# A change to a kernel

A Trainium2 kernel in raw Bass. Each change is traced through the code before it is run; then its result is given, and at the end why.

## The inputs

From the reference program:

~~~python
D_MODEL = 1024
BATCH = 1
SEQ = 512
DEPTH = 2
DEC_BATCH = 8
DEC_SEQ = 1
PAST_LEN = 1024
PAGE_SIZE = 128
HEAD_DIM = 64
N_FOX_HEADS = 8
N_RET_HEADS = 8
FOX_WIDTH = N_FOX_HEADS * HEAD_DIM
RET_WIDTH = N_RET_HEADS * HEAD_DIM
EVEN_IN = 3 * FOX_WIDTH + N_FOX_HEADS + 4 * RET_WIDTH
CONV_WIDTH = 3
D_FF = 2816
Q_BLOCK = 128
RET_CHUNK = 128
RET_ANGLE_BASE = 10000.0
N_EVEN = (DEPTH + 1) // 2
N_ODD = DEPTH // 2
N_MOD = 9
DEEPNORM_ALPHA = (2.0 * DEPTH) ** 0.25
DEEPNORM_BETA = (8.0 * DEPTH) ** -0.25
LN_EPS = 1e-5
GN_EPS = 1e-6
kernel_name = "fox_retnet_shortconv_macaron_deepnorm_adaln_step"
_drawn_inputs = setup_inputs
def setup_inputs(seed: int = 0) -> dict:
    key = jax.random.key(seed)
    k = jax.random.split(key, 24)
    def nrm(kk, shape, scale):
        return jax.random.normal(kk, shape, jnp.float32) * scale
    n_pages = PAST_LEN // PAGE_SIZE
    used = DEC_BATCH * n_pages
    n_phys = used + max(1, used // 4)
    page_table = jax.random.permutation(k[0], n_phys)[:used].reshape(DEC_BATCH, n_pages).astype(jnp.int32)
    d = D_MODEL
    return {
        "x_prompt": nrm(k[1], (BATCH, SEQ, d), 1.0),
        "x_sample": nrm(k[2], (DEC_BATCH, DEC_SEQ, d), 1.0),
        "cache_k": nrm(k[3], (N_EVEN, n_phys, PAGE_SIZE, N_FOX_HEADS, HEAD_DIM), 1.0),
        "cache_v": nrm(k[4], (N_EVEN, n_phys, PAGE_SIZE, N_FOX_HEADS, HEAD_DIM), 1.0),
        "cache_logf": jax.nn.log_sigmoid(3.0 + nrm(k[5], (N_EVEN, n_phys, PAGE_SIZE, N_FOX_HEADS), 1.0)),
        "state_ret": nrm(k[6], (N_EVEN, DEC_BATCH, N_RET_HEADS, HEAD_DIM, HEAD_DIM), 0.5),
        "state_conv": nrm(k[7], (N_ODD, DEC_BATCH, CONV_WIDTH - 1, d), 1.0),
        "page_table": page_table,
        "c_prompt": nrm(k[8], (BATCH, d), 1.0),
        "c_sample": nrm(k[9], (DEC_BATCH, d), 1.0),
        "w_ada": nrm(k[10], (DEPTH, d, N_MOD * d), 0.5 * d ** -0.5),
        "b_ada": nrm(k[11], (DEPTH, N_MOD * d), 0.01),
        "w_ffn_in": nrm(k[12], (DEPTH, 2, d, 2 * D_FF), d ** -0.5),
        "w_ffn_out": nrm(k[13], (DEPTH, 2, D_FF, d), DEEPNORM_BETA * D_FF ** -0.5),
        "ln_g": 1.0 + nrm(k[14], (DEPTH, 3, d), 0.01),
        "ln_b": nrm(k[15], (DEPTH, 3, d), 0.01),
        "w_in_even": nrm(k[16], (N_EVEN, d, EVEN_IN), d ** -0.5),
        "b_forget": 3.0 + nrm(k[17], (N_EVEN, N_FOX_HEADS), 0.5),
        "w_out_even": nrm(k[18], (N_EVEN, d, d), DEEPNORM_BETA * d ** -0.5),
        "w_in_odd": nrm(k[19], (N_ODD, d, 3 * d), d ** -0.5),
        "conv_w": nrm(k[20], (N_ODD, CONV_WIDTH, d), CONV_WIDTH ** -0.5),
        "w_out_odd": nrm(k[21], (N_ODD, d, d), DEEPNORM_BETA * d ** -0.5),
    }
def setup_inputs(seed=0):
    import zlib
    import numpy as np
    out = dict(_drawn_inputs(seed))
    spreads = {}
    factors = {'cache_k': 3.452, 'cache_logf': 23.76}
    for name, (base, spread) in spreads.items():
        noise = np.random.default_rng([zlib.crc32(name.encode()), seed]).standard_normal(out[name].shape)
        drawn = base * np.exp(spread * noise) if base else spread * noise
        out[name] = __import__('jax').numpy.asarray(drawn.astype(out[name].dtype))
    for name, factor in factors.items():
        out[name] = (out[name] * factor).astype(out[name].dtype)
    return out
~~~

## The kernel

This version passes the check below. Parts that the changes do not touch are left out, as marked.

~~~python
import concourse.bass as bass
from concourse import mybir
from contextlib import ExitStack
import numpy as np
D = 1024
KT = D // 128
SEQ = 512
NS = 8
HP, HS = SEQ // 2, NS // 2
HT = HP + HS
NTOK = SEQ + NS
DFF = 2816
FT = DFF // 128
FH = FT // 2
NSUB = 6
MT = 3 * KT
# ... lines 17 to 29 left out
NADA = 3
ADA_W = 256
GROUPS = MT * 128 // ADA_W
GATE_GROUP = 2 * D // ADA_W
PIECES = {2: ((0, 1), (2,), (3, 4), (5,)), 1: ((0, 1, 2), (3, 4, 5))}
FFN = (0, 2, 3, 5)
EVEN, ODD = 1, 4
# ... lines 37 to 44 left out
def host_tables():
# ... lines 46 to 49 left out
    sel = np.zeros((128, 8, 128), f)
    for r in range(8):
        sel[r, r, :] = 1
    delta = np.zeros((128, 8, 8), f)
# ... lines 54 to 57 left out
    for m in range(4):
        gdec[:64, m] = np.exp(lg[2 * m])
        gdec[64:, m] = np.exp(lg[2 * m + 1])
    tail = np.zeros((128, 4, 8), f)
    for j in range(4):
        for h in range(8):
            tail[:, j, h] = np.exp((f(SEQ - 1.0) - (128 * j + p).astype(f)) * lg[h])
    heads = np.zeros((128, 544), f)
    for m in range(4):
        heads[:64, m * 8 + 2 * m] = heads[64:, m * 8 + 2 * m + 1] = 1.0 / HD
        heads[2 * m, 32 + m * 128:32 + m * 128 + 64] = heads[2 * m + 1, 32 + m * 128 + 64:32 + m * 128 + 128] = 1
    bd = np.zeros((128, 128), f)
# ... lines 70 to 79 stand in the diff
    causal = np.where(p[None, :] <= p[:, None], f(0), f(-1e30)).astype(f)
    perm = np.zeros((128, 128), f)
    for d in range(128):
        perm[d, (d + 32) % 64 + 64 * (d // 64)] = 1
    inv = (f(1.0) / (f(10000.0) ** np.linspace(0.0, 1.0, 32, dtype=f))).astype(f)
    pos = np.concatenate([np.arange(SEQ), np.full(NS, NPG * PAGE)]).astype(f)
    ang = (pos[:, None] * inv[None, :]).astype(f).T
    cos = np.tile(np.cos(ang), (4, 1)).astype(f)
    sin = np.concatenate([-np.sin(ang), np.sin(ang)] * 2, axis=0).astype(f)
    even = np.concatenate([tri, strict, causal, perm, cos, sin], axis=1)
    decay = np.zeros((NH, 128, SEQ), f)
# ... lines 91 to 94 left out
def build_step(nc, a, out, last=NSUB):
# ... lines 96 to 103 left out
    with ctx:
        top = [(nc.sbuf_base + 31) // 32 * 32]
        def region(size):
            at = top[0]
# ... lines 108 to 110 left out
        def put(name, shape, dt, at):
            return nc.alloc_sbuf_tensor_at(name, shape, dt, offset=at)
        def new(name, shape, dt=F32):
            size = 4
            for s in shape[1:]:
                size *= s
            return put(name, shape, dt, region(size))
        def sem(name):
            return ctx.enter_context(nc.semaphore(name))
        x = new("x", [128, KT, 2, HT])
        R_H = region(2 * 4 * KT * NTOK)
        h_hi = put("h_hi", [128, KT, 2, HT], F32R, R_H)
        h_lo = put("h_lo", [128, KT, 2, HT], F32R, R_H + 4 * KT * NTOK)
        R_HID = region(2 * 4 * FT * NTOK)
        hid_hi = put("hid_hi", [128, FT, 2, HT], F32R, R_HID)
        hid_lo = put("hid_lo", [128, FT, 2, HT], F32R, R_HID + 4 * FT * NTOK)
        raw = new("raw", [128, 2, FH, 128])
        w_hi = new("w_hi", [128, 2, FH, 128], F32R)
# ... lines 129 to 138 stand in the diff
        p_rows = put("p_rows", [128, 4, 128], F32, R_H + 16384)
        s_rows = put("s_rows", [NS, D], F32, R_H + 16384 + 2048)
        ada_first = put("ada_first", [128, 4, KT, 512], F32, R_HID + 4 * KT * NTOK)
        ada_fifth = put("ada_fifth", [128, KT, 512], F32, R_ADA)
        h32 = put("h32", [128, KT, 2, HT], F32, R_HID)
        y_rows = put("y_rows", [128, 4, D], F32, R_HID)
        ys_rows = put("ys_rows", [NS, D], F32, R_HID + 16384)
# ... lines 146 to 154 left out
        res = new("res", [128, 1710])
        ident, ones, mean_w = res[:, 0:128], res[:, 128:256], res[:, 256:384]
        lane, gdec = res[:, 384:385], res[:, 385:389]
        tail = res[:, 389:421].rearrange("p (j h) -> p j h", j=4)
# ... lines 159 to 170 stand in the diff
        samp_t = new("samp_t", [128, KT, 8])
        eps_ln = new("eps_ln", [128, 1])
        LN_G, LN_B, CONV_W, C_AT = 144, 192, 256, 280
        QF, KF, VF, QR, KR, VR, GR = range(0, 28, 4)
        proj = put("proj", [128, 28, NTOK], F32, R_HID)
        R_TOK = R_HID + 28 * 4 * NTOK
        kf_tok, vf_tok, vr_tok, kr_tok = (put(t, [128, 4, FOXW], F32, R_TOK + 8192 * u)
                                          for u, t in enumerate(("kf_tok", "vf_tok", "vr_tok", "kr_tok")))
# ... lines 179 to 238 left out
        ps = ctx.enter_context(nc.psum_tensor("ps", [128, 8, 512], F32))
# ... lines 240 to 248 left out
        cond_ready = sem("cond_ready")
# ... lines 250 to 255 left out
        ada_full = [sem(f"ada_full{k}") for k in range(NADA)]
        ada_used = sem("ada_used")
# ... lines 258 to 280 left out
        h32_done = sem("h32_done")
        h32_samp = sem("h32_samp")
        samp_mod = sem("samp_mod")
# ... lines 284 to 291 stand in the diff
        y_t = sem("y_t")
        y_copied = sem("y_copied")
        stored = sem("stored")
        named = {}
        def ev(name):
            if name not in named:
                named[name] = sem(name)
            return named[name]
# ... lines 300 to 306 left out
        def store(eng, dst, src):
            eng.dma_start(dst, src).then_inc(stored, 16)
# ... lines 309 to 314 left out
        def is_first(i):
            return isinstance(i, int) and i == 0
# ... lines 317 to 333 left out
        def ada_view(n):
            return w_view(a["w_ada"][n // 3])[:, :, (n % 3) * MT * 128:(n % 3 + 1) * MT * 128]
        def first_ada(g):
            return ada_fifth[:, :, :] if g == 4 else ada_first[:, g % 5]
        def centre(eng, n, part):
            eng.wait_ge(mean_ready, n + 1)
            for t in range(*((0, CENTRE), (CENTRE, KT if n + 1 == last else KT - 1))[part]):
# ... lines 341 to 352 stand in the diff
            pool.wait_ge(mod_steps, mod_steps_before(n) + (5 if n else 2))
            if n == 0:
                pool.wait_ge(x_copied, KT + 1)
# ... lines 356 to 366 left out
        def _(sp):
            def chunk(c, k, src, kt):
                if not (isinstance(c, int) and c < 2):
                    sp.wait_ge(chunk_cut, c - 1)
                sp.dma_start(raw[:, k, 0:kt, :], src).then_inc(raw_full[k], 16)
            def pieces(n, i, pieces_now):
# ... lines 373 to 379 stand in the diff
                                 ).then_inc(ada_full[q % NADA], 16)
            def even_loads(chunk):
                c0 = chunks_before(EVEN)
                for k in range(2):
                    chunk(c0 + k, k, even_in[:, :, k * 128:(k + 1) * 128], KT)
# ... lines 385 to 402 left out
                sp.wait_ge(ada_used, MT * 2)
# ... lines 404 to 453 left out
            sp.dma_start(res[:, :], a["t_res"]).then_inc(consts_in, 16)
# ... lines 455 to 464 left out
            def first(g):
                sp.dma_start(first_ada(g), ada_view(0)[:, :, g * 512:(g + 1) * 512]).then_inc(first_full[g], 16)
# ... lines 467 to 477 left out
            for n in range(last):
# ... lines 479 to 514 left out
                if n == ODD:
                    sp.wait_ge(ev("tail_rows_ready"), 2)
# ... lines 517 to 531 left out
        def _(pool):
            def even_pool():
                pool.wait_ge(chunk_used, chunks_before(EVEN) + 28)
# ... lines 535 to 538 left out
                    pool.wait_ge(ev("later_ready"), NPG - 1 - g)
                    pool.tensor_tensor(later[:, :, g:g + 1], later[:, :, g + 1:g + 2], past[:, :, g + 1:g + 2], ALU.add
                                       ).then_inc(ev("later_ready"), 1)
                pool.wait_ge(ev("tables_in"), 16)
# ... lines 543 to 548 stand in the diff
                pool.wait_ge(hi_cut, c + 1)
                pool.tensor_tensor(w_lo[:, k, 0:kt, :], raw[:, k, 0:kt, :], w_hi[:, k, 0:kt, :].bitcast(F32),
                                   ALU.subtract).then_inc(chunk_cut, 1)
            for n in range(last):
                for second in (False, True):
# ... lines 554 to 558 left out
                    if second:
                        if n == EVEN:
                            for m in range(4):
                                pool.wait_ge(ev("hn_sq_done"), m + 1)
                                pool.wait_ge(ev("gate_silu"), m + 1)
                                pool.tensor_tensor(proj[:, VR + m], proj[:, VR + m], proj[:, GR + m], ALU.mult
                                                   ).then_inc(ev("hn_gated"), 1)
                        per_tile = count // KT
                        def second_body(i):
# ... lines 568 to 575 stand in the diff
                        if n:
                            centre(pool, n - 1, 1)
                        modulate_samples(pool, n)
                        with pool.Fori(1, count // 2) as i:
                            body(i)
                        if n == EVEN:
                            even_pool()
            centre(pool, last - 1, 1)
        @block.tensor
        def _(pe):
            def product(c, k, q, kt, hi, lo, kt0=0, start=True, stop=True, between=None):
                pe.wait_ge(chunk_cut, c + 1)
                for t in range(kt):
                    if between:
                        between(t)
                    for step, (w, v) in enumerate(((w_hi, hi), (w_hi, lo), (w_lo, hi))):
# ... lines 592 to 594 left out
                                           stop=stop and t == kt - 1 and step == 2)
                mm.then_inc(chunk_used, 1)
            def turn_group(n, g):
# ... lines 598 to 618 stand in the diff
                pe.wait_ge(chunk_cut, c + 2)
                for u in range(KT + LAG):
                    for k, t, q in ((0, u, q0), (1, u - LAG, q1)):
# ... lines 622 to 625 left out
                        for step, (w, v) in enumerate(((w_hi, h_hi), (w_hi, h_lo), (w_lo, h_hi))):
# ... lines 627 to 635 left out
            for k, r in ((0, 128), (1, 112), (2, 96), (3, 128)):
                mm = pe.transpose(ps[:, 0, k * 128:k * 128 + r], p_rows[0:r, k, :], ident[0:r, 0:r])
            mm.then_inc(params_t, 1)
# ... lines 639 to 645 stand in the diff
            def first_turned(g):
                pe.wait_ge(rows_copied, g + 1)
                for q in range(4 * g, 4 * g + 4):
                    pe.transpose(ps[:, 6 if g < 4 else 7, q * 9:q * 9 + 9],
                                 ada_rows[:, g % 4, (q % 4) * 128:(q % 4) * 128 + 128], ident[0:9, 0:9]).then_inc(ada_used, 1)
            pe.wait_ge(cond_ready, 1)
# ... lines 652 to 688 left out
            def even_pe():
# ... lines 690 to 695 left out
                pe.wait_ge(mod_steps, mod_steps_before(EVEN + 1))
# ... lines 697 to 801 left out
                def score(h, j):
                    r, m = slice(64 * (h % 2), 64 * (h % 2) + 64), h // 2
                    if j == 0:
                        if h:
                            pe.wait_ge(ev("bias_done"), 4 * h)
                        pe.matmul(ps[:, 6, :], sel[:, h, :], c_heads[:, :], start=True, stop=True).then_inc(ev("c_spread"), 1)
# ... lines 808 to 810 left out
                    if j < 4:
                        pe.matmul(ps[:, u % 2, 0:(j + 1) * 128], proj[r, QF + m, j * 128:(j + 1) * 128],
                                  proj[r, KF + m, 0:(j + 1) * 128], start=True, stop=True).then_inc(ev("scores_done"), 1)
                    else:
                        k = j - 4
                        pe.matmul(ps[:, u % 2, 0:SEQ - k * 128], proj[r, KR + m, k * 128:(k + 1) * 128],
                                  proj[r, QR + m, k * 128:SEQ], start=True, stop=True).then_inc(ev("scores_done"), 1)
# ... lines 818 to 920 left out
            for n in range(last):
                if n in FFN:
# ... lines 923 to 943 left out
                    def body(i):
                        for j in range(2):
                            for k in range(2):
                                if k == 0 and not (n == 0 and is_first(i)):
                                    pe.wait_ge(drained, 2 * (KT * n + i * 2 + j - 1))
                                now = PIECES[2][2 * j + k] if n + 1 < last else ()
# ... lines 950 to 958 left out
                else:
                    if n == EVEN:
                        even_pe()
                        hi, lo = h_hi, h_lo
                    else:
                        odd_pe()
                        hi, lo = mix_hi, mix_lo
                    def body(i):
                        for k in range(2):
                            pe.wait_ge(drained, 2 * (KT * n + i * 2 + k - 1))
                            now = PIECES[1][k] if n + 1 < last else ()
# ... lines 970 to 993 left out
        def _(act):
# ... lines 995 to 1013 left out
            def modulate_act(n):
                m = n % 2
                act.wait_ge(mod_steps, mod_steps_before(n) + (5 if n else 2))
                for t in range(KT):
# ... lines 1018 to 1023 left out
                    act.activation(h_hi[:, t], h32[:, t], ACT.Identity).then_inc(h_hi_done, 1)
            def cut(c, k, kt):
# ... lines 1026 to 1028 left out
                act.activation(w_hi[:, k, 0:kt, :], raw[:, k, 0:kt, :], ACT.Identity).then_inc(hi_cut, 1)
            def even_act():
                c0 = chunks_before(EVEN)
                def body(i, more=True):
                    for k in range(2):
# ... lines 1034 to 1039 left out
                        act.activation(tile[:, 0:SEQ].rearrange("p (h c) -> p h c", h=2), ps[:, 2 * k:2 * k + 2, 0:HP],
                                       ACT.Identity).then_inc(ev("copied"), 1)
                        act.activation(tile[:, SEQ:NTOK].rearrange("p (h c) -> p h c", h=2), ps[:, 2 * k:2 * k + 2, HP:HT],
                                       ACT.Identity).then_inc(ev("copied"), 1)
# ... lines 1044 to 1046 left out
                act.activation(fg_hi[:, :, :], w_fg[:, :, :], ACT.Identity).then_inc(ev("fg_cut"), 1)
# ... lines 1048 to 1052 left out
                act.activation(q_s[:, :], ps[0:NS, 4, :], ACT.Identity).then_inc(ev("q_s_ready"), 1)
# ... lines 1054 to 1058 left out
                for b in range(NS):
                    act.wait_ge(ev("q_spread"), b + 1)
                    act.activation(q_all[:, b, :], ps[:, 4 + 2 * (b % 2), :], ACT.Identity).then_inc(ev("q_spread_copied"), 1)
# ... lines 1062 to 1079 left out
                for m in range(4):
                    act.activation(proj[:, GR + m], proj[:, GR + m], ACT.Silu).then_inc(ev("gate_silu"), 1)
                act.wait_ge(ev("c_made"), 1)
                act.activation(c_cols[:, :, :].rearrange("p j h -> p (j h)"), ps[:, 5, 0:4 * NH], ACT.Identity).then_inc(ev("c_copied"), 1)
                act.activation(c_heads[:, :], ps[0:NH, 6, :], ACT.Identity).then_inc(ev("c_copied"), 1)
                for u, rows in enumerate((k_s, v_s, vr_s)):
                    act.wait_ge(ev("s_rows_t"), u + 1)
                    act.activation(rows[:, :], ps[0:NS, 4 + u, :], ACT.Identity).then_inc(ev("tok_copied"), 1)
                act.wait_ge(ev("ret_state_made"), 1)
                for t in range(2):
                    r = slice(64 * t, 64 * t + 64)
                    act.activation(ret_state[r, :, :], ps[r, 7, :].rearrange("p (m c) -> p m c", m=4)[:, :, 64 * t:64 * t + 64],
                                   ACT.Identity).then_inc(ev("ret_state_ready"), 1)
# ... lines 1093 to 1095 left out
                act.activation(sm["new"][:, :], sm["new"][:, :], ACT.Exp).then_inc(ev("s_exp"), 1)
                act.wait_ge(ev("ret_s_made"), 1)
                for t in range(2):
                    r = slice(64 * t, 64 * t + 64)
                    act.activation(proj[r, VR:VR + 4, SEQ:NTOK], ps[r, t, 256:288].rearrange("p (m b) -> p m b", m=4),
                                   ACT.Identity).then_inc(ev("ret_s_copied"), 1)
# ... lines 1102 to 1133 left out
                for m in range(4):
# ... lines 1135 to 1137 left out
                    act.activation(hn_sq[:, m % 2, :], proj[:, VR + m], ACT.Square).then_inc(ev("hn_sq_done"), 1)
# ... lines 1139 to 1142 left out
                for t in range(KT):
                    if t >= 4:
                        act.wait_ge(ev("hn_scaled"), t - 3)
                    act.activation(h_hi[:, t, :, 0:HP], mixed_tile(t)[:, 0:SEQ].rearrange("p (h c) -> p h c", h=2),
                                   ACT.Identity).then_inc(ev("cat_hi"), 1)
                act.wait_ge(ev("fox_s_done"), 1)
                for u, first in enumerate((VF, VR)):
                    act.activation(h_hi[:, 4 * u:4 * u + 4, :, HP:HT],
                                   proj[:, first:first + 4, SEQ:NTOK].rearrange("p t (h c) -> p t h c", h=2),
                                   ACT.Identity).then_inc(ev("cat_hi"), 1)
                for k in range(2):
                    cut(chunks_before(EVEN, True) + k, k, KT)
            def odd_act():
                c0 = chunks_before(ODD)
                def body(i):
                    for j in range(2):
# ... lines 1159 to 1164 left out
                        act.activation(cg[:, :, :], pair(0), ACT.Identity).then_inc(ev("cg_copied"), 1)
                        cut(c0 + i * 6 + q + 4, q % 2, KT)
                        act.wait_ge(ev("conv_steps"), m * 12 + 11)
                        act.activation(mix_hi[:, bass.ds(m, 1)].rearrange("p a h c -> p (a h) c"), mixed[:, j],
                                       ACT.Identity).then_inc(ev("mixed_hi"), 1)
                body(0)
                affine(ODD - 1)
# ... lines 1172 to 1174 left out
                act.activation(tail_rows[:, 0, :], ps[:, 7, 0:128], ACT.Identity).then_inc(ev("tail_rows_ready"), 1)
                act.activation(tail_rows[0:2 * KT, 1, :], ps[0:2 * KT, 7, 128:256], ACT.Identity).then_inc(ev("tail_rows_ready"), 1)
            def second_product(n):
                c0 = chunks_before(n, True)
# ... lines 1179 to 1204 stand in the diff
                        beyond = static and i * 2 * per_tile + u + 2 >= KT * per_tile
                        chunk = None
                        if not beyond or next_kt:
                            chunk = (c0 + i * 2 * per_tile + u + 2, u % 2, next_kt if beyond else kt)
# ... lines 1209 to 1218 stand in the diff
                            if t == KT // 2:
                                act.wait_ge(half_summed, n + 1)
                                act.activation(shift[:, :, :], pair(2), ACT.Identity, scale=2.0).then_inc(shift_ready, 1)
                            squares(n, SQUARES_WITH[t])
# ... lines 1223 to 1237 stand in the diff
            copy_rows(0)
            copy_rows(1)
            for t in range(KT):
                act.wait_ge(x_t, t + 1)
                act.activation(x[:, t, :, 0:HP], ps[:, 2 + t % 2, :].rearrange("p (h c) -> p h c", h=2),
                               ACT.Identity).then_inc(x_copied, 1)
            act.wait_ge(x_t, KT + 1)
            act.activation(x[:, :, :, HP:HT], ps[:, 4, 0:64].rearrange("p (t h c) -> p t h c", t=KT, h=2),
                           ACT.Identity).then_inc(x_copied, 1)
# ... lines 1247 to 1254 left out
            act.wait_ge(ada_used, MT)
            for n in range(last):
                if n - 1 in (EVEN, ODD):
                    act.wait_ge(*((ev("kv_stored"), 32) if n - 1 == EVEN else (ev("tails_stored"), 32)))
                if n in FFN:
                    f0 = FT * ffns_before(n)
                    def body(i, final):
                        for j in range(2):
# ... lines 1263 to 1267 left out
                            act.activation(silu_a[:, j], pair(2 * j), ACT.Silu).then_inc(silu_done, 1)
                            cut(c + 3, 1, kt)
                            act.wait_ge(gate_done, f0 + i * 2 + j + 1)
                            act.activation(hid_hi[:, bass.ds(i * 2 + j, 1)].rearrange("p a h c -> p (a h) c"), gated[:, j], ACT.Identity).then_inc(hid_hi_done, 1)
# ... lines 1272 to 1284 left out
            for j in range(4):
                for g in range(2):
                    act.wait_ge(y_t, 2 * j + g + 1)
                    act.activation(y_rows[:, j, g * 512:(g + 1) * 512], ps[:, 2 + g, :], ACT.Identity).then_inc(y_copied, 1)
            act.wait_ge(y_t, 9)
            act.activation(ys_rows[:, :].rearrange("p (g c) -> p g c", g=2), ps[0:NS, 4:6, :], ACT.Identity).then_inc(y_copied, 1)
        @block.vector
        def _(dve):
            def modulation(n):
# ... lines 1294 to 1296 left out
                else:
                    dve.wait_ge(ada_used, 2 * KT)
# ... lines 1299 to 1309 left out
            def add_bias(n, q0, q1):
                bias = params[:, n * MT + q0:n * MT + q1].unsqueeze(2).to_broadcast([128, q1 - q0, 9])
                bank, at = (6, 9 * q0) if q0 < 2 * KT else (7, ADA_W if n else 9 * q0)
                dve.tensor_tensor(mod[:, n % 2, q0:q1], ps[:, bank, at:at + 9 * (q1 - q0)].rearrange("p (q c) -> p q c", c=9),
                                  bias, ALU.add).then_inc(mod_steps, 1)
            def gate(n):
                if n:
                    dve.wait_ge(ada_turned, GROUPS * n)
                else:
                    dve.wait_ge(ada_used, MT)
# ... lines 1320 to 1322 left out
                dve.tensor_scalar(v, v, (0.5 if n in FFN else 1.0) / ALPHA, None, ALU.mult).then_inc(mod_steps, 1)
# ... lines 1324 to 1334 left out
            def low(n, t):
                dve.wait_ge(h_hi_done, KT * n + t + 1)
                dve.tensor_tensor(h_lo[:, t], h32[:, t], h_hi[:, t].bitcast(F32), ALU.subtract).then_inc(h_lo_done, 1)
# ... lines 1338 to 1360 left out
            def distance(n, t):
# ... lines 1362 to 1364 left out
                elif t == 2:
                    dve.wait_ge(squared, KT * n + 1)
                dve.tensor_tensor(sq[:, t % 2], x[:, t], shift[:, :, :], ALU.subtract).then_inc(shifted, 1)
# ... lines 1368 to 1370 left out
                        dve.wait_ge(sq_added, a0 + t - 2)
                    dve.tensor_tensor(sq_sum[:, :, :], sq_sum[:, :, :], sq[:, (t - 1) % 2], ALU.add
                                      ).then_inc(sq_added, 1)
# ... lines 1374 to 1381 stand in the diff
                if n:
# ... lines 1383 to 1390 stand in the diff
                    residual(n, t // 2, t % 2, t % 2)
                    if t == KT // 2:
                        dve.wait_ge(shift_ready, n + 1)
# ... lines 1394 to 1396 left out
            def norm(n):
                d0 = 3 * n
                dve.wait_ge(mean_ready, n + 1)
                dve.tensor_tensor(shift[:, :, :], mean[:, :, :], shift[:, :, :], ALU.subtract).then_inc(delta_steps, 1)
# ... lines 1401 to 1404 left out
                dve.tensor_tensor(dev, pair(0), shift[:, :, :], ALU.subtract).then_inc(delta_steps, 1)
# ... lines 1406 to 1412 left out
            def then(name, instruction, count=1):
# ... lines 1414 to 1424 left out
            def even_dve():
                dve.wait_ge(ev("fg_cut"), 1)
                dve.tensor_tensor(fg_lo[:, :, :], w_fg[:, :, :], fg_hi[:, :, :].bitcast(F32), ALU.subtract).then_inc(ev("fg_cut"), 1)
# ... lines 1428 to 1442 left out
                for d, v, w in zip(both(logf), both(lf_a), both(lf_b)):
                    dve.tensor_tensor(d, v, w, ALU.subtract).then_inc(ev("logf_ready"), 1)
                dve.wait_ge(ev("logf_ready"), 2)
                dve.tensor_tensor(sm["col"][0:NS, :].rearrange("p (b h) -> p b h", b=NS),
                                  logf[0:NS, 4:5, :].to_broadcast([NS, NS, NH]), delta, ALU.mult).then_inc(ev("lfnd_ready"), 1)
# ... lines 1448 to 1490 left out
                link(dve.tensor_copy(sm["new"][:, :], ps[:, 5, 0:64]))
# ... lines 1492 to 1495 left out
                dve.tensor_tensor(sm["max"][:, :], sm["max"][:, :], sm["new"][:, :], ALU.max).then_inc(ev("s_reduced"), 1)
# ... lines 1497 to 1510 left out
                dve.tensor_tensor(s_pg, s_pg, wide(ps[:, 5, 64:128]), ALU.subtract).then_inc(ev("s_shifted"), 1)
                dve.tensor_tensor(sm["new"][:, :], sm["new"][:, :], ps[:, 5, 64:128], ALU.subtract).then_inc(ev("s_shifted"), 1)
# ... lines 1513 to 1517 left out
                link(dve.tensor_tensor(sm["new"][:, :], sm["new"][:, :], sm["den"][:, :], ALU.mult))
                link(dve.tensor_tensor(s_pg, s_pg, wide(sm["den"][:, :]), ALU.mult))
                rest()
                dve.tensor_tensor(sm["col"][0:NS, :].rearrange("p (b h) -> p b h", b=NS),
                                  sm["new"][0:NS, :].rearrange("p (b h) -> p b h", b=NS), delta, ALU.mult).then_inc(ev("p_samp"), 1)
# ... lines 1523 to 1555 left out
                for h in range(NH):
# ... lines 1557 to 1559 left out
                    dve.tensor_tensor(own[h].rearrange("p (h d) -> p h d", h=NH),
                                      ps[0:NH, 7, :].rearrange("p (h d) -> p h d", h=NH),
                                      delta[:, :, 0:1].to_broadcast([NH, NH, HD]), ALU.mult).then_inc(ev("own_kept"), 1)
                    if h + 1 < NH:
                        normalise(h + 1)
                    if h % 2:
                        m = h // 2
                        dve.wait_ge(ev("ret_av"), h + 1)
                        dve.tensor_copy(proj[:, VR + m, 0:SEQ], ps[:, 5, :]).then_inc(ev("o_read"), 1)
                        dve.wait_ge(ev("fox_av"), h + 1)
                        dve.tensor_copy(proj[:, VF + m, 0:SEQ], ps[:, 4, :]).then_inc(ev("o_read"), 1)
                for m in range(4):
                    tile = proj[:, VR + m]
                    dve.wait_ge(ev("hn_mean"), m + 1)
                    dve.tensor_tensor(tile.rearrange("p (h c) -> p h c", h=2), tile.rearrange("p (h c) -> p h c", h=2),
                                      pair(m), ALU.subtract).then_inc(ev("hn_centred"), 1)
# ... lines 1576 to 1580 left out
                def low_part(t):
                    dve.wait_ge(ev("cat_hi"), t + 1)
                    dve.tensor_tensor(h_lo[:, t, :, 0:HP], mixed_tile(t)[:, 0:SEQ].rearrange("p (h c) -> p h c", h=2),
                                      h_hi[:, t, :, 0:HP].bitcast(F32), ALU.subtract).then_inc(ev("cat_lo"), 1)
# ... lines 1585 to 1598 left out
                for u, first in enumerate((VF, VR)):
                    dve.wait_ge(ev("cat_hi"), KT + u + 1)
                    dve.tensor_tensor(h_lo[:, 4 * u:4 * u + 4, :, HP:HT],
                                      proj[:, first:first + 4, SEQ:NTOK].rearrange("p t (h c) -> p t h c", h=2),
                                      h_hi[:, 4 * u:4 * u + 4, :, HP:HT].bitcast(F32), ALU.subtract).then_inc(ev("cat_lo"), 1)
            def odd_dve():
# ... lines 1605 to 1609 left out
                def body(i):
                    for j in range(2):
# ... lines 1612 to 1614 left out
                        steps = ev("conv_steps")
                        dve.wait_ge(steps, s0)
                        dve.wait_ge(ev("cg_copied"), m + 1)
                        dve.wait_ge(chunk_used, c0 + i * 6 + 3 * j + 3)
                        dve.tensor_tensor(half2(up[:, 2:2 + SEQ]), cg[:, :, 0:HP], ps[:, 2:4, 0:HP], ALU.mult).then_inc(steps, 1)
                        dve.tensor_tensor(half2(up_s[:, :]), cg[:, :, HP:HT], ps[:, 2:4, HP:HT], ALU.mult).then_inc(steps, 1)
                        dve.wait_ge(steps, s0 + 1)
                        dve.tensor_scalar(z[:, :], up[:, 2:2 + SEQ], w[2], None, ALU.mult).then_inc(steps, 1)
                        dve.wait_ge(steps, s0 + 3)
                        dve.scalar_tensor_tensor(z[:, :], up[:, 1:1 + SEQ], w[1], z[:, :], ALU.mult, ALU.add).then_inc(steps, 1)
                        dve.wait_ge(steps, s0 + 4)
                        dve.scalar_tensor_tensor(z[:, :], up[:, 0:SEQ], w[0], z[:, :], ALU.mult, ALU.add).then_inc(steps, 1)
                        old = [past[:, q, :, bass.ds(m, 1)].rearrange("p b a -> p (b a)") for q in range(2)]
                        dve.tensor_scalar(z_s[:, :], up_s[:, :], w[2], None, ALU.mult).then_inc(steps, 1)
                        dve.wait_ge(steps, s0 + 6)
                        dve.scalar_tensor_tensor(z_s[:, :], old[1], w[1], z_s[:, :], ALU.mult, ALU.add).then_inc(steps, 1)
                        dve.wait_ge(steps, s0 + 7)
                        dve.scalar_tensor_tensor(z_s[:, :], old[0], w[0], z_s[:, :], ALU.mult, ALU.add).then_inc(steps, 1)
                        dve.wait_ge(steps, s0 + 8)
                        if not is_first(i):
                            dve.wait_ge(ev("mixed_hi"), m - 1)
                        dve.tensor_tensor(mixed[:, j, :, 0:HP], half2(z[:, :]), ps[:, 4 + 2 * j:6 + 2 * j, 0:HP], ALU.mult).then_inc(steps, 1)
                        dve.tensor_tensor(mixed[:, j, :, HP:HT], half2(z_s[:, :]), ps[:, 4 + 2 * j:6 + 2 * j, HP:HT], ALU.mult).then_inc(steps, 1)
                        dve.tensor_copy(tail_p[:, :, bass.ds(m, 1)].rearrange("p j a -> p (j a)"), up[:, SEQ:SEQ + 2]).then_inc(steps, 1)
                        dve.tensor_copy(tail_s[:, :, 1, bass.ds(m, 1)].rearrange("p b a -> p (b a)"), up_s[:, :]).then_inc(steps, 1)
                        dve.wait_ge(ev("mixed_hi"), m + 1)
                        t = bass.ds(m, 1)
                        dve.tensor_tensor(mix_lo[:, t].rearrange("p a h c -> p (a h) c"), mixed[:, j],
                                          mix_hi[:, t].rearrange("p a h c -> p (a h) c").bitcast(F32), ALU.subtract
                                          ).then_inc(ev("mixed_lo"), 1)
                loop(dve, True, KT // 2, body)
            dve.wait_ge(params_t, 1)
            for k, r in ((0, 128), (1, 112), (2, 96), (3, 128)):
# ... lines 1648 to 1656 stand in the diff
            for n in range(last):
                if n in FFN:
                    f0 = FT * ffns_before(n)
                    def body(i):
                        for j in range(2):
                            dve.wait_ge(chunk_used, chunks_before(n) + i * 4 + 2 * j + 2)
                            dve.wait_ge(silu_done, f0 + i * 2 + j + 1)
                            if not (n == 0 and is_first(i)):
# ... lines 1665 to 1668 left out
                            dve.tensor_tensor(hid_lo[:, m].rearrange("p a h c -> p (a h) c"), gated[:, j],
                                              hid_hi[:, m].rearrange("p a h c -> p (a h) c").bitcast(F32),
                                              ALU.subtract).then_inc(hid_lo_done, 1)
# ... lines 1672 to 1680 left out
            dve.wait_ge(ln_done, KT * last)
# ... lines 1682 to 1703 left out
~~~

## The check

Each version is built for the chip and then run in the instruction-level simulator with its race detector on. The run must end, and the outputs must be finite and agree with the reference within bounds. A version can fail by a data race, a semaphore race, a deadlock, NaN or inf, wrong values, a read of memory that it has not written, or a refusal by the build. The simulator fills memory that was never written with NaN and refuses most reads of bytes that still belong to an earlier tile.

## Change 1, to the kernel above

~~~diff
--- before.py
+++ after.py
@@ -70,10 +70,11 @@
     bd[:64, :64] = bd[64:, 64:] = 1.0 / HD
     unit = np.zeros((128, 8, 8), f)
     unit[:, np.arange(8), np.arange(8)] = 1
-    two_parts = np.zeros((128, 9), f)
-    two_parts[np.arange(18), np.arange(18) % 9] = 1
+    four_parts = np.zeros((128, 9), f)
+    for r in range(9):
+        four_parts[r::32, r] = 1
     res = np.concatenate([ident, ones, ones / D, p[:, None].astype(f), gdec, tail.reshape(128, 32),
-                          delta.reshape(128, 64), sel.reshape(128, 1024), bd, unit.reshape(128, 64), two_parts], axis=1)
+                          delta.reshape(128, 64), sel.reshape(128, 1024), bd, unit.reshape(128, 64), four_parts], axis=1)
     tri = np.zeros((128, 896), f)
     tri[np.arange(896)[None, :] - 384 >= p[:, None]] = 1
     strict = (p[:, None] > p[None, :]).astype(f)
@@ -129,10 +130,7 @@
         w_lo = new("w_lo", [128, 2, FH, 128], F32R)
         R_ADA = region(4 * 4096)
         ada_w = put("ada_w", [128, NADA, KT // 2, ADA_W], F32, R_ADA)
-        ada_sums = put("ada_sums", [18, ADA_W], F32, R_ADA + NADA * 4096)
-        ada_parts = {place: tuple(put(f"ada_{part}_{name}", [128, NADA, KT // 2, ADA_W], F32R, at + u * NADA * 4096)
-                                  for u, part in enumerate(("hi", "lo")))
-                     for place, name, at in ((False, "h", R_H), (True, "proj", R_HID))}
+        ada_sums = put("ada_sums", [128, ADA_W], F32, R_ADA + NADA * 4096)
         R_TMP = region(5 * 4 * NTOK)
         ada_rows = put("ada_rows", [9, 4, 512], F32, R_TMP)
         x_rows = put("x_rows", [128, 4, D], F32, R_H)
@@ -159,12 +157,11 @@
         delta = res[0:8, 421:485].rearrange("p (b h) -> p b h", b=8)
         sel = res[0:8, 485:1509].rearrange("p (r c) -> p r c", r=8)
         head_mean = res[:, 1509:1637]
-        two_parts = res[0:18, 1701:1710]
+        four_parts = res[:, 1701:1710]
         unit = res[0:8, 1637:1701].rearrange("p (b c) -> p b c", b=8)
         params = new("params", [128, 4 * 128])
         c_t = new("c_t", [128, KT, 9])
-        c_act = new("c_act", [128, KT, 9])
-        c_parts = new("c_parts", [128, KT, 18], F32R)
+        c_act = new("c_act", [128, KT, 32])
         mod = new("mod", [128, 2, MT, 9])
         mod_b = new("mod_b", [128, KT, 9])
         samp8 = new("samp8", [128, 8])
@@ -284,8 +281,7 @@
         samp_out = sem("samp_out")
         rows_made = sem("rows_made")
         rows_copied = sem("rows_copied")
-        ada_hi_cut = sem("ada_hi_cut")
-        ada_cut = sem("ada_cut")
+        c_blank = sem("c_blank")
         ada_turned = sem("ada_turned")
         h_hi_done = sem("h_hi_done")
         h_lo_done = sem("h_lo_done")
@@ -341,12 +337,6 @@
                 centre_tile(eng, t, part)
         def centre_tile(eng, t, part):
             eng.tensor_tensor(x[:, t], x[:, t], mean[:, :, :], ALU.subtract).then_inc(centred[part], 1)
-        def low_pieces(eng, n, i, now):
-            hi, lo = ada_parts[n == EVEN]
-            for q in now:
-                eng.wait_ge(ada_hi_cut, n * MT + i * 6 + q + 1)
-                eng.tensor_tensor(lo[:, q % NADA], ada_w[:, q % NADA], hi[:, q % NADA].bitcast(F32),
-                                  ALU.subtract).then_inc(ada_cut, 1)
         two = lambda v: v.rearrange("p (h c) -> p h c", h=2)
         def modulate_samples(pool, n):
             m = n % 2
@@ -373,7 +363,7 @@
                 for q in pieces_now:
                     c = (n - 1) * MT + i * 6 + q
                     if not (n == 1 and is_first(i) and q < NADA):
-                        sp.wait_ge(ada_cut, c - NADA + 1)
+                        sp.wait_ge(ada_used, MT + c - NADA + 1)
                     half = q % 2 * (KT // 2)
                     sp.dma_start(ada_w[:, q % NADA, :, :],
                                  ada_view(n)[:, half:half + KT // 2, bass.ds(i * 3 * ADA_W + q // 2 * ADA_W, ADA_W)]
@@ -543,6 +533,7 @@
                 for u in range(8):
                     pool.wait_ge(ev("rot_made"), u + 1)
                     pool.tensor_tensor(proj[:, QR + u], proj[:, QR + u], cos_t, ALU.mult).then_inc(ev("rot_cos"), 1)
+            pool.memset(c_act[:, :, :], 0.0).then_inc(c_blank, 1)
             pool.memset(eps_ln[:, :], LN_EPS / ALPHA ** 2).then_inc(eps_ready, 1)
             pool.memset(eps_gn[:, :], GN_EPS).then_inc(eps_ready, 1)
             def cut(c, k, kt):
@@ -568,8 +559,6 @@
                             for u, now in enumerate(PIECES[per_tile]):
                                 c = chunks_before(n, True) + i * 2 * per_tile + u
                                 cut(c, u % 2, kt)
-                                if n in FFN and n + 1 < last:
-                                    low_pieces(pool, n, i, now)
                         loop(pool, False, KT // 2, second_body)
                     else:
                         body(0)
@@ -598,21 +587,20 @@
                 pe.wait_ge(rows_copied, 6 + (n - 1) * GROUPS + g + 1)
                 bank, at = (6, g * 18) if g < GATE_GROUP else (7, ADA_W + (g - GATE_GROUP) * 18)
                 for u in range(2):
-                    mm = pe.matmul(ps[:, bank, at + u * 9:at + u * 9 + 9], ada_sums[:, u * 128:(u + 1) * 128], two_parts,
+                    mm = pe.matmul(ps[:, bank, at + u * 9:at + u * 9 + 9], ada_sums[:, u * 128:(u + 1) * 128], four_parts,
                                    start=True, stop=True)
                 mm.then_inc(ada_turned, 1)
             def pieces(n, i, pieces_now):
-                hi, lo = ada_parts[n - 1 == EVEN]
                 for q in pieces_now:
                     if q % 2 == 0 and not (is_first(i) and q == 0):
                         turn_group(n, i * 3 + (q // 2 - 1))
-                    pe.wait_ge(ada_cut, (n - 1) * MT + i * 6 + q + 1)
+                    if n - 1 == ODD and is_first(i) and q == 0:
+                        pe.wait_ge(ev("tail_rows_ready"), 2)
+                    pe.wait_ge(ada_full[q % NADA], (n - 1) * MT // NADA * 16 + i * 32 + q // NADA * 16 + 16)
                     for t in range(KT // 2):
                         at = q % 2 * (KT // 2) + t
-                        pe.matmul(ps[0:18, 7, 0:ADA_W], c_parts[:, at, :], hi[:, q % NADA, t, :],
-                                  start=at == 0, stop=False)
-                        mm = pe.matmul(ps[0:9, 7, 0:ADA_W], c_parts[:, at, 0:9], lo[:, q % NADA, t, :],
-                                       start=False, stop=at == KT - 1)
+                        mm = pe.matmul(ps[32 * t:32 * t + 32, 7, 0:ADA_W], c_act[:, at, :], ada_w[:, q % NADA, t, :],
+                                       start=at < KT // 2, stop=at >= KT // 2)
                     mm.then_inc(ada_used, 1)
             def first_products(n, q0, q1):
                 c = chunks_before(n)
@@ -639,7 +627,7 @@
             def first_rows(g, tiles):
                 pe.wait_ge(first_full[g], 16)
                 for t in tiles:
-                    mm = pe.matmul(ps[0:9, (0, 1, 0, 1, 4, 5)[g], :], c_act[:, t, :], first_ada(g)[:, t, :],
+                    mm = pe.matmul(ps[0:9, (0, 1, 0, 1, 4, 5)[g], :], c_act[:, t, 0:9], first_ada(g)[:, t, :],
                                    start=t == 0, stop=t == KT - 1)
                 if t == KT - 1:
                     mm.then_inc(rows_made, 1)
@@ -1179,26 +1167,16 @@
                 per_tile = 2 if n in FFN else 1
                 kt, next_kt = tiles_of_product(n, True), next_tiles(n, True)
                 steps = PIECES[per_tile]
-                hi = ada_parts[n == EVEN][0]
-                def high_piece(i, q):
-                    if not (is_first(i) and q < NADA):
-                        act.wait_ge(ada_used, (n + 1) * MT + i * 6 + q - NADA + 1)
-                    act.wait_ge(ada_full[q % NADA], n * MT // NADA * 16 + i * 32 + q // NADA * 16 + 16)
-                    act.activation(hi[:, q % NADA], ada_w[:, q % NADA], ACT.Identity).then_inc(ada_hi_cut, 1)
                 def group_sums(i, q):
                     act.wait_ge(ada_used, (n + 1) * MT + i * 6 + q + 1)
-                    act.activation(ada_sums[:, :], ps[0:18, 7, 0:ADA_W], ACT.Identity).then_inc(rows_copied, 1)
-                def modulation_parts(i, now, then, chunk=None):
-                    cuts = [((now[-1] if len(now) > 1 else now[-1] + 1) - 0.5, 2, 0)] if chunk else []
-                    for _, what, q in sorted([(q, 0, q) for q in now if q % 2] + [(q - NADA, 1, q) for q in then] + cuts):
-                        if what == 2:
+                    act.activation(ada_sums[:, :], ps[:, 7, 0:ADA_W], ACT.Identity).then_inc(rows_copied, 1)
+                def modulation_sums(i, now, chunk):
+                    cuts = [((now[-1] if len(now) > 1 else now[-1] + 1) - 0.5, 0)] if chunk else []
+                    for q, sums in sorted([(q, 1) for q in now if q % 2] + cuts):
+                        if sums:
+                            group_sums(i, q)
+                        else:
                             cut(*chunk)
-                        elif what == 0:
-                            group_sums(i, q)
-                        elif q < 6:
-                            high_piece(i, q)
-                        else:
-                            high_piece(i + 1, q - 6)
                 def body(i):
                     for u, now in enumerate(steps):
                         static = isinstance(i, int)
@@ -1209,10 +1187,7 @@
                         if n + 1 == last and chunk:
                             cut(*chunk)
                         if n + 1 < last:
-                            then = (steps + (tuple(q + 6 for q in steps[0]),))[u + 1]
-                            if static and i == KT // 2 - 1 and then[0] >= 6:
-                                then = ()
-                            modulation_parts(i, now, then, chunk)
+                            modulation_sums(i, now, chunk)
                         t, tile_ends = 0, (u + 1) % per_tile == 0
                         if static and i >= KT // 4 and tile_ends:
                             t = i * 2 + u // per_tile
@@ -1223,15 +1198,12 @@
                 act.wait_ge(chunk_used, c0)
                 if n == EVEN:
                     act.wait_ge(ev("cat_lo"), 10)
-                if n + 1 < last:
-                    modulation_parts(0, (), steps[0])
                 loop(act, True, KT // 4, body)
                 body(KT // 4)
                 body(KT // 4 + 1)
             act.wait_ge(c_ready, 1)
-            act.activation(c_act[:, :, :], c_t[:, :, :], ACT.Silu).then_inc(cond_ready, 1)
-            act.wait_ge(cond_ready, 1)
-            act.activation(c_parts[:, :, 0:9], c_act[:, :, :], ACT.Identity).then_inc(cond_ready, 1)
+            act.wait_ge(c_blank, 1)
+            act.activation(c_act[:, :, 0:9], c_t[:, :, :], ACT.Silu).then_inc(cond_ready, 1)
             def copy_rows(g):
                 act.wait_ge(rows_made, g + 1)
                 act.activation(ada_rows[:, g % 4, :], ps[0:9, (0, 1, 0, 1, 4, 5)[g], :], ACT.Identity).then_inc(rows_copied, 1)
@@ -1374,8 +1346,6 @@
             def residuals(n, product_done):
                 def body(i):
                     for j in range(2):
-                        if n not in FFN and n + 1 < last:
-                            low_pieces(dve, n, i, PIECES[1][j])
                         product_done(i, j)
                         residual(n, i, j, j)
                 dve.wait_ge(mod_steps, mod_steps_before(n + 1))
@@ -1383,8 +1353,6 @@
                     dve.wait_ge(ln_done, KT * n)
                 loop(dve, True, KT // 4, body)
                 for t in range(KT // 2, KT):
-                    if n not in FFN and n + 1 < last:
-                        low_pieces(dve, n, t // 2, PIECES[1][t % 2])
                     if t == MODULATE_AT and n + 1 < last:
                         modulation(n + 1)
                     product_done(t // 2, t % 2)
@@ -1648,9 +1616,6 @@
                 dve.tensor_copy(params[:, k * 128:k * 128 + r], ps[:, 0, k * 128:k * 128 + r]).then_inc(params_ready, 1)
             dve.wait_ge(params_ready, 4)
             dve.tensor_copy(c_t[:, :, :], params[:, C_AT:C_AT + 72].rearrange("p (b t) -> p t b", b=9)).then_inc(c_ready, 1)
-            dve.wait_ge(cond_ready, 2)
-            dve.tensor_tensor(c_parts[:, :, 9:18], c_act[:, :, :], c_parts[:, :, 0:9].bitcast(F32), ALU.subtract
-                              ).then_inc(cond_ready, 1)
             modulation(0)
             modulate(0)
             gate(0)
~~~

### Trace

1. Hunks in order.
 - `host_tables`: `two_parts` (18 rows) becomes `four_parts`, rows `r::32`, still 9 columns of `res`.
 - Buffers: `ada_sums` goes from 18 to 128 partitions; `ada_parts` is gone.
 - `res` view: `four_parts = res[:, 1701:1710]`. `c_act` widens to [128, 8, 32]; `c_parts` is gone.
 - Semaphores: `ada_hi_cut` and `ada_cut` removed, `c_blank` added; `low_pieces` removed.
 - SP: reuse of `ada_w` waits on `ada_used`.
 - Pool: memset of `c_act`; low pieces removed.
 - PE: `turn_group` contracts over 128 rows; `pieces` does fp32 products in four 32-partition slices of bank 7, with waits on `ada_full` and `tail_rows_ready`; `first_rows` slices `c_act` to 0:9.
 - ACT: high pieces removed, `modulation_sums` keeps sums and chunk cuts; Silu waits for `c_blank`.
 - DVE: low pieces and the `c_parts` subtraction removed.

2. Arithmetic. Is each input tile counted once? Piece q even has `at` = 0..3, q odd has 4..7, with t = at % 4. Slice t receives at = t with `start=True` and at = 4+t with `start=False`. Output rows 32t+r hold x(t)+x(t+4) for condition r. `four_parts[r::32, r] = 1` picks r, 32+r, 64+r and 96+r. Their sum covers all eight tiles. Rows 9..31 of each slice come from blank columns of `c_act` and have zero weights, giving zero, provided step 6 holds.

3. Written bits. Do four open groups in bank 7 clear one another? The Trainium skill's PSUM page puts a start's clearing at bank × the quadrants written. Each group owns one quadrant, so the start of t=1 leaves t=0's bits. `turn_group` writes all 128 partitions of bank 7 for g >= 8, also with start, at columns 256 and up. It is called only when q is even, before that q's products; between q=2 and q=3, or 4 and 5, no turn occurs. Finished turned columns lose only bits and keep data.

4. Operand rules. Output starts are 0, 32, 64, 96, each 32 partitions; stationary is [128, 32], moving [128, 256], both F32. The column follows the output start, and the TensorE page allows these four starts. All four use the same row tile, so the warning about different row tiles in one bank does not apply. The output is 256 fp32, half a bank. The turn is [128,128] against [128,9], both F32. Legal.

5. Space. `ada_sums` uses 1024 bytes per partition at R_ADA+12288, inside the 16384-byte region. `c_act` grows from 288 to 1024 bytes while 576 bytes of `c_parts` go, a growth of 160. The total cannot be formed from the printed lines.

6. Is `c_act` filled before PE reads it? Pool memsets it all and increments `c_blank`; ACT waits `c_blank` 1, writes 0:9 and increments `cond_ready`; PE waits `cond_ready` 1. The increment follows both writes. `cond_ready` now ends at 1. No printed wait asks for more; lines 652 to 688 are left out.

7. DMA to PE counts. Wait value is `(n - 1) * MT // NADA * 16 + i * 32 + q // NADA * 16 + 16`. For n=1, i=0, q=0: 16; q=3: 32, the second load of slot 0. For i=1, q=0: 48, third load. For i=3, q=5: 96+16+16 = 128, eighth load of slot 2. For n=2 the base is 128. Each is exact.

8. Reuse of `ada_w`. `ada_used` reaches 24 in `first_turned`, then one per piece. Load c overwrites piece c-3, whose increment gives 24+c-2; the wait is `MT + c - NADA + 1`, the same. At n=1, i=0, q=3: 25, piece 0 finished. At the last c=23: 45, piece 20 finished. The increment sits on the last of four matmuls, and the TensorE page has matmuls completing in program order. A slot's next load starts only after PE passed its previous full count, so no two loads share a semaphore in flight.

9. Can PE overwrite sums before ACT copies them? At q=2 `turn_group` waits `rows_copied` for group 0, which ACT increments after reading all of `ps[:, 7, 0:ADA_W]`. At i=1, q=0 it turns group 2 first. At i=3, q=4 it turns group 10. ACT rewrites `ada_sums` only after `ada_used` of a piece placed after the turn in PE order. Closed both ways.

10. Does ACT's order deadlock? Per_tile 2: u=0 gives cut then sums(1); u=1 cut; u=2 sums(3), cut; u=3 sums(5), cut. PE before finishing chunk 0 needs the previous sums(5), already done; q=2 belongs to u=1 and needs sums(1), behind a cut that needs only chunk 0. In chunk 2, q=4 needs sums(3), issued before its cut. Per_tile 1: sums(1), cut; then sums(3), cut, sums(5). PE needs sums(1) for q=2 and sums(3) for q=4, both before the cuts. No cycle.

11. Does SP's later wait close one? Load q waits for use of q-3. Per_tile 1: loads 3,4,5 wait for 0,1,2, used in the earlier chunk; loads 0,1,2 of the next trip wait for 3,4,5, used in the chunk before. Interleaving with chunk loads is in left-out lines; the printed dependence always points to earlier chunks, which SP feeds up to two ahead.

12. Removed waits: what else did `ada_cut` order? It passed through ACT and DVE or Pool, so it also held PE off bank 7 while ACT and DVE read it.
 - n=0: `gate(0)` reads bank 7, columns 144..215, overlapping 0:256. It precedes the FFN body on DVE, whose `hid_lo_done` the second product depends on; the exact PE wait is left out.
 - EVEN: ACT's `ret_state` reads and DVE's `own_kept` reads of bank 7 precede `cat_hi` and `cat_lo` on those FIFO engines, from which `h_hi` and `h_lo` come.
 - ODD: ACT's tail copies read `ps[:, 7, 0:128]` and `ps[0:2 * KT, 7, 128:256]`, after the last mixed tile and so unordered by the mixed tiles alone. The new `pe.wait_ge(ev("tail_rows_ready"), 2)` at q=0 covers both increments. ACT never waits for that piece before making them.

13. The aliases of the removed parts in R_H and R_HID vanish, taking hazards away. `ada_sums` overlaps `ada_fifth`; its first write waits `ada_used` >= 26, after the rows from `ada_fifth` were turned.

14. Weighing. No fault follows from the printed lines. The riskiest new access is the direct write of bank 7 in all quadrants at ODD's first piece; the `tail_rows_ready` wait closes it. Left-out SP order and any hidden `cond_ready` wait are the remaining doubt. The forecast is that the version passes.

Verdict before the run: it passes the check (chance of passing: 83 in 100).

### Result

The version passed the check. It also gave the right result on a Trainium2 chip.

## Why change 1 passed

A near version failed with a data race:

~~~text
PsumBankConflict: PSUM bank conflict (core 0): PE WRITE(ps) and the earlier Activation READ(ps) both use PSUM bank 7, partitions 0-31, and nothing orders them: the earlier instruction is Activation instruction #825 and engine PE is only synchronized with Activation instructions through #823.
Prior Instruction I-14159 : ACT Activation out=[dt.float32@tail_rows_148_set+128:[[256, 16], [1, 128]]] in=[dt.float32@ps_set+3712:[[4096, 16], [1, 128]], 0, 1, 0] func=ActivationFunctionType.Identity  update:S[tail_rows_ready]++1
[cut]
~~~

From that version to this one:

~~~diff
--- before.py
+++ after.py
@@ -595,4 +595,6 @@
                     if q % 2 == 0 and not (is_first(i) and q == 0):
                         turn_group(n, i * 3 + (q // 2 - 1))
+                    if n - 1 == ODD and is_first(i) and q == 0:
+                        pe.wait_ge(ev("tail_rows_ready"), 2)
                     pe.wait_ge(ada_full[q % NADA], (n - 1) * MT // NADA * 16 + i * 32 + q // NADA * 16 + 16)
                     for t in range(KT // 2):
~~~

The easiest place to break is PE's first modulation piece beside the product of `ODD`. It writes `ps[32 * t:32 * t + 32, 7, 0:ADA_W]`, while ACT's two tail copies read bank 7: `ps[:, 7, 0:128]` and `ps[0:2 * KT, 7, 128:256]`.

In the kernel before the change this order came indirectly. ACT made its high piece after the tail copies, `ada_hi_cut` released `low_pieces` on DVE, and PE waited on `ada_cut`. The change removes that chain; the new wait on `ada_full` orders PE only after the load.

The near version lacks only `pe.wait_ge(ev("tail_rows_ready"), 2)` and its guard. Its message names a PE write of bank 7, partitions 0-31, against ACT #825, with PE synchronized only through #823. The read begins at `ps_set+3712`, which is 7 × 512 + 128, covers 16 partitions and writes `tail_rows+128`: the second tail copy. The value 2 covers both copies, since each increments once on completion.

The deciding rule is in the message and on the Trainium skill's PSUM page: accesses of two engines to one bank and quadrant need an order, even in different columns. The same page gives clearing by bank and quadrant, so the four sums of `pieces` stay separate.

The trace in hindsight. The forecast was right. Step 12 decided it: it found the order that `ada_cut` had carried and the wait that replaces it. Step 3 is false in "It is called only when q is even": `pieces` turns groups 0 to 10, eleven, while `GROUPS` is 3072 / 256 = 12 and `gate` waits for `GROUPS * n`, so group 11 needs another call in left-out lines. Steps 6, 11 and 12 leaned on left-out lines for `cond_ready`, the order of SP's loads, and PE's wait at n = 0. The passing run settles in the simulator that none of these deadlocks or races, and its build that the space not summed in step 5 suffices; the chip run separately gave the right result.

To carry over. When an intermediate stage between a load and a matmul is removed, list every earlier reader of the matmul's PSUM bank and quadrants that the stage's semaphore had ordered, and check that the remaining waits cover the last of them on each engine.
